# A change to a kernel

A Trainium2 kernel in raw Bass. Each change is traced through the code before it is run; then its result is given, and at the end why.

## The inputs

From the reference program:

~~~python
D_MODEL = 1024
BATCH = 1
SEQ = 512
DEPTH = 1
PLE_DIM = 256
HEAD_DIM = 64
D_CONF = 3 * D_MODEL // 8
D_SHORT = 3 * D_MODEL // 8
D_POOL = D_MODEL - D_CONF - D_SHORT
D_IN = 2 * D_CONF + 3 * D_SHORT + D_POOL
IN_SPLITS = tuple(int(v) for v in np.cumsum([D_CONF, D_CONF, D_SHORT, D_SHORT, D_SHORT]))
CONF_KERNEL = 31
SHORT_KERNEL = 3
POOL_WINDOWS = (2, 4, 8, 16)
N_POOL_GROUPS = len(POOL_WINDOWS)
POOL_GROUP = D_POOL // N_POOL_GROUPS
N_EXPERTS = 32
TOP_K = 4
D_EXPERT = D_MODEL
SWIGLU_LIMIT = 7.0
SWIGLU_ALPHA = 1.702
MOE_BLOCK = 128
LN_EPS = 1e-5
DEEPNORM_ALPHA = float((2 * DEPTH) ** 0.25)
DEEPNORM_BETA = float((8 * DEPTH) ** -0.25)
CTX_LEN = 256
GRID_W = 64
CHUNK = 64
EPS = 1e-6
A_HEADS = 8
A_DK = 128
A_DV = 128
A_CONV = 3
B_HEADS = 8
B_DK = 128
B_DV = 128
P_HEADS = 8
P_NKEYS = 128
P_EXPERTS = P_NKEYS * P_NKEYS
P_TOPK = 16
P_DQ = 128
P_BLOCK = 128
A_QKV = A_HEADS * (2 * A_DK + A_DV)
A_GATE = A_HEADS * A_DV
A_AB = 4 * A_HEADS
def setup_inputs(seed=0):
    out = dict(first_inputs(seed))
    for name, value in second_inputs(seed + 1).items():
        if name != "x":
            out[name + "_2"] = value
    return out
def setup_inputs(seed=0):
    import zlib
    import numpy as np
    out = dict(_drawn_inputs(seed))
    spreads = {}
    factors = {'conv_a_b': 3.426,
     'ln_a_b': 4.742,
     'router_b': 3.22,
     'b_gate_up': 8.0,
     'b_down': 6.585,
     'ln2_b': 2.712,
     'ctx_2': 6.857,
     'c_ctx_2': 8.0,
     'b_ada_2': 4.49,
     'norm1_w_2': 8.0,
     'a_log_2': 3.041,
     'gdn_norm_w_2': 8.0,
     'lb_logits_2': 8.0,
     'hg_norm_w_2': 8.0,
     'norm2_w_2': 8.0,
     'w_query_2': 8.0,
     'sub_keys_2': 8.0,
     'expert_u_2': 8.0,
     'expert_v_2': 8.0,
     'final_norm_w_2': 2.96}
    for name, (base, spread) in spreads.items():
        noise = np.random.default_rng([zlib.crc32(name.encode()), seed]).standard_normal(out[name].shape)
        drawn = base * np.exp(spread * noise) if base else spread * noise
        out[name] = __import__('jax').numpy.asarray(drawn.astype(out[name].dtype))
    for name, factor in factors.items():
        out[name] = (out[name] * factor).astype(out[name].dtype)
    return out
~~~

## The kernel

This version passes the check below. Parts that the changes do not touch are left out, as marked.

~~~python
from contextlib import ExitStack
import concourse.bass as bass
import numpy as np
from concourse import mybir
F32 = mybir.dt.float32
F32R = mybir.dt.float32r
U32 = mybir.dt.uint32
I32 = mybir.dt.int32
ACT = mybir.ActivationFunctionType
ALU = mybir.AluOpType
AX = mybir.AxisListType
P = 128
# ... lines 13 to 22 left out
        self.eng, self.sem = eng, sem
# ... lines 24 to 50 left out
def need(eng, sem, value):
    if not isinstance(value, int) or value > 0:
        eng.wait_ge(sem, value)
# ... lines 54 to 74 left out
    def sem(self, name):
        self.sems.append(self.nc.alloc_semaphore(f"{self.phase}_{name}"))
        return self.sems[-1]
    def block(self):
        return self.ctx.enter_context(self.nc.Block())
class Projection:
    SLOTS = 4
    def __init__(self, s, name, w, first, tiles, moving, psum, split=False):
# ... lines 83 to 91 left out
        self.products = s.sem(name + "_products")
        self.taken = s.sem(name + "_taken")
        assert tiles % self.SLOTS == 0
    def loads(self, eng, after=None):
        def body(i):
            for n in range(self.SLOTS):
                need(eng, self.products, (i - 1) * self.SLOTS + n + 1)
# ... lines 99 to 104 left out
    def multiply(self, pe):
        def body(i):
            for n in range(self.SLOTS):
# ... lines 108 to 119 left out
                last.then_inc(self.products, 1)
# ... lines 121 to 129 left out
    def take(self, eng, copy):
        def body(i):
            for n in range(self.SLOTS):
                eng.wait_ge(self.products, i * self.SLOTS + n + 1)
# ... lines 134 to 137 left out
        self.sem, self.names, self.done, self.waited = sem, names, 0, {}
# ... lines 139 to 150 left out
        self.sem, self.names, self.at = sem, names, 0
# ... lines 152 to 172 left out
class Modulation:
    def __init__(self, s, w, blocks, bank, turn, silu_c, mod, b_ada, two, ready):
# ... lines 175 to 179 left out
        self.products, self.taken, self.turned, self.added = (s.sem(f"ada_{n}") for n in ("products", "taken", "turned", "added"))
    def load(self, sp, i):
        need(sp, self.products, i - 1)
        sp.dma_start(self.slots[i % 2][:], self.w[self.blocks[i]]).then_inc(self.loaded[i % 2], 16)
    def multiply(self, pe, i):
# ... lines 185 to 189 left out
        last.then_inc(self.products, 1)
    def take(self, act, i):
        act.wait_ge(self.products, i + 1)
# ... lines 193 to 205 left out
def mixer_phase(nc, d):
    ORDER = (0, 3, 1, 4, 2, 5, 15, 16, 9, 12, 10, 13, 11, 14, 6, 7, 8)
    SLOTS = 4
    with Scope(nc, "mix") as s:
# ... lines 210 to 236 left out
        names = ("small_loaded", "padding_zeroed", "ramp_ready", "x_loaded", "products", "taken", "pool_products", "mean_a", "var_a",
                 "squared_a", "rooted_a", "gated_a", "silu_made", "out_products", "mean_1", "squared_1", "var_1", "rooted_1", "normed_1",
                 "dve_steps", "rows_cleared", "mod_stored", "h_stored")
        (loads, zeroed, ramp, x_loaded, products, taken, pool_products, mean_a, var_a, squared_a, rooted_a, gated_a, silu_made,
# ... lines 241 to 249 left out
        def _(v):
# ... lines 251 to 279 left out
            for m in range(2):
                summed = o.mark(v.tensor_copy(psums[:, m, 1, 16:], z[:, 15 + m]))
            src = 1
            for g, w in enumerate(WINDOWS):
                h, dst, part, m = w // 2, 1 - src, slice(64 * (g % 2), 64 * (g % 2) + 64), g // 2
                tap(2, 15 + 4 * g)
                v.wait_ge(dve, summed)
                summed = o.mark(v.tensor_tensor(psums[:, :, dst, body], psums[:, :, src, body], psums[:, :, src, 16 - h:16 - h + SEQ], ALU.add))
                tap(2, 16 + 4 * g)
                v.wait_ge(dve, summed)
# ... lines 290 to 337 left out
        def _(sp):
            def load_in(n):
                need(sp, products, n - SLOTS + 1)
# ... lines 341 to 362 left out
        def _(pool):
# ... lines 364 to 391 left out
            for n, part in enumerate(clear):
                pool.wait_ge(products, min(n + 1, IN))
# ... lines 394 to 396 left out
        def _(pe):
            pe.wait_ge(x_loaded, 16 * DC)
            for n in range(IN):
# ... lines 400 to 403 left out
                last.then_inc(products, 1)
# ... lines 405 to 447 left out
        def _(act):
            def evict(n):
                act.wait_ge(products, n + 1)
# ... lines 451 to 491 left out
def route_phase(nc, d):
    with Scope(nc, "route") as s:
# ... lines 494 to 503 left out
        before = s.sb("before", [P, P])
# ... lines 505 to 539 left out
        scattered, stored, stored2 = s.sem("rows_scattered"), s.sem("small_stored"), s.sem("rest_stored")
# ... lines 541 to 633 left out
        def _(pool):
# ... lines 635 to 650 left out
            for t in range(TT):
                for k in range(TOP):
                    pool.indirect_dma_start(out=d["rows"], out_offset=bass.IndirectOffsetOnAxis(ap=desti[:, t, k:k + 1], axis=0),
                                            in_=htok[:, t, :], in_offset=None).then_inc(scattered, 16)
            pool.wait_ge(scattered, 16 * TT * TOP)
# ... lines 656 to 738 left out
        made, bias_cut = s.sem("consts_made"), s.sem("bias_cut")
# ... lines 740 to 1070 left out
def combine_phase(nc, d):
    with Scope(nc, "combine") as s:
# ... lines 1073 to 1095 left out
        small, rest_loaded, ctx_loaded, dest_loaded = (s.sem(n) for n in (
            "small_loaded", "rest_loaded", "context_loaded", "dest_loaded"))
        gathered = [s.sem(f"rows_gathered{t}") for t in range(TT)]
        made, dve, rooted, swapped, taken, squared, stored = (s.sem(n) for n in (
            "made", "dve_steps", "rooted", "swapped", "taken", "squared", "stored"))
# ... lines 1101 to 1107 left out
        def _(v):
# ... lines 1109 to 1124 left out
            v.wait_ge(rooted, 1)
# ... lines 1126 to 1134 left out
            v.wait_ge(rooted, 4)
# ... lines 1136 to 1163 left out
        def _(pool):
# ... lines 1165 to 1174 left out
            for t in range(TT):
                for k in range(TOP):
                    pool.indirect_dma_start(out=got[:, t, k], out_offset=None, in_=d["expert_rows"],
                                            in_offset=bass.IndirectOffsetOnAxis(ap=dest[:, t, k:k + 1], axis=0)).then_inc(gathered[t], 16)
        @block.tensor
        def _(pe):
# ... lines 1181 to 1189 left out
            for c in range(DC):
                pe.wait_ge(squared, c + 1)
# ... lines 1192 to 1197 left out
        def _(act):
# ... lines 1199 to 1203 left out
            act.activation(rstd[:], rstd[:], ACT.Sqrt).then_inc(rooted, 1)
# ... lines 1205 to 1207 left out
            for c in range(DC):
                act.wait_ge(taken, c + 1)
                need(act, swapped, DC + c - 1 if c > 1 else 0)
                act.activation(sq[:, c % 2], xT[:, c], ACT.Square).then_inc(squared, 1)
            act.wait_ge(swapped, 2 * DC)
            act.activation(root[:, 0:SEQ], sumx[:], ACT.Ln, scale=1.0 / D, bias=eps[:]).then_inc(rooted, 1)
            act.activation(root[:, SEQ:], sumc[:], ACT.Ln, scale=1.0 / D, bias=eps[:]).then_inc(rooted, 1)
            act.wait_ge(rooted, 3)
            act.activation(root[:], root[:], ACT.Exp, scale=-0.5).then_inc(rooted, 1)
# ... lines 1217 to 1222 left out
HEADS = 8
# ... lines 1224 to 1230 left out
def input_phase(nc, d):
    with Scope(nc, "zin") as s:
# ... lines 1233 to 1290 left out
        def _(act):
# ... lines 1292 to 1297 left out
            for tile in range(BOTH):
                i, n = tile // 4, tile % 4
                act.wait_ge(both.products, tile + 1)
# ... lines 1301 to 1304 left out
            for tile in range(ONLY):
                i, n = tile // 4, tile % 4
                act.wait_ge(only.products, tile + 1)
# ... lines 1308 to 1323 left out
def delta_phase(nc, d):
# ... lines 1325 to 1327 left out
    LAST = LEVELS - 1
    with Scope(nc, "gdn") as s:
# ... lines 1330 to 1366 left out
        small, made, stored, pre_v, pre_a, pre_t, grow_stored = (s.sem(n) for n in (
            "small_loaded", "made", "stored", "setup_dve", "setup_act", "setup_pe", "grow_stored"))
# ... lines 1369 to 1384 left out
        products = lambda l, g: [] if l < 1 else [f"wt_{g}"] if l > LAST else [f"u{l}_{g}"] * (l < LAST) + [f"ut{l}_{g}"]
        levels_pe = []
        for l in range(1, LEVELS + 1):
            for g, before in ((0, (l - 1, 2)), (1, (l, 0)), (2, (l, 1))):
                levels_pe += [f"t{l}_{g}" if l <= LAST else f"u_{g}"] + products(*before)
# ... lines 1390 to 2004 left out
def scan_phase(nc, d):
# ... lines 2006 to 2012 left out
    with Scope(nc, "gla") as s:
# ... lines 2014 to 2038 left out
        small, made, stored, lbs = s.sem("small_loaded"), s.sem("made"), s.sem("stored"), s.sem("bounds")
# ... lines 2040 to 2274 left out
        def _(ve):
# ... lines 2276 to 2340 left out
            def gated(h):
# ... lines 2342 to 2346 left out
            for p in PERIODS:
# ... lines 2348 to 2351 left out
                if head(p - 2):
                    gated(p - 2)
# ... lines 2354 to 2366 left out
def merge_phase(nc, d, th, tl, tok):
    TILES, SLOTS = 3 * DC, 4
    with Scope(nc, "merge") as s:
# ... lines 2370 to 2385 left out
        names = ("x2_loaded", "small_loaded", "made", "sigs", "w_high", "w_low", "products", "taken", "oa_high", "oa_low", "ob_high", "ob_low",
                 "merged", "merged_high", "merged_low", "scale_made", "squared", "summed", "rooted", "scaled", "t_made", "t_high", "t_low",
                 "turned", "tok_made", "stored")
        (x2_l, small, made, sigs, w_high, w_low, products, taken, oa_high, oa_low, ob_high, ob_low, merged, merged_high, merged_low,
         scale_made, squared, summed, rooted, scaled, t_made, t_high, t_low, turned, tok_made, stored) = (s.sem(n) for n in names)
        block = s.block()
        @block.vector
        def _(v):
# ... lines 2394 to 2407 left out
            for n in range(DC):
                v.wait_ge(products, n + 1)
# ... lines 2410 to 2414 left out
            for n in range(DC):
                k = DC + n
                v.wait_ge(products, k + 1)
# ... lines 2418 to 2425 left out
            for n in range(DC):
                k = 2 * DC + n
                v.wait_ge(products, k + 1)
# ... lines 2429 to 2432 left out
            v.wait_ge(rooted, 2)
# ... lines 2434 to 2478 left out
        def _(pe):
            def sum_of(c):
                pe.wait_ge(squared, c + 1)
                pe.matmul(total[:], ones[:], sq[:, c % 2], start=c == 0, stop=c == DC - 1).then_inc(summed, 1)
            for k in range(TILES):
                pe.wait_ge(w_low, k + 1)
                need(pe, taken, k - 3)
                ready, xh, xl = ((oa_low, mh, ml), (ob_low, th, tl), (merged_low, mh, ml))[k // DC]
                for c in range(DC):
                    if k % DC == 0:
                        pe.wait_ge(ready, c + 1)
                    one = slice(c * P, (c + 1) * P)
                    last = split_matmul(pe, bank[k % 4][:], (high[:, k % SLOTS, one], low_part[:, k % SLOTS, one]),
                                        (xh[:, c], xl[:, c]), start=c == 0, stop=c == DC - 1)
                last.then_inc(products, 1)
                if k == 2 * DC:
                    pe.wait_ge(made, 4)
                if k > 2 * DC:
                    sum_of(k - 2 * DC - 1)
            sum_of(DC - 1)
            for c in range(DC):
                pe.wait_ge(t_made, c + 1)
                last = pe.transpose(turn[c // 4][:, c % 4 * P:(c % 4 + 1) * P], t[:, c, SEQ - P:SEQ], ident[:])
                if c % 4 == 3:
                    last.then_inc(turned, 1)
        @block.scalar
        def _(act):
            def cut(k):
                act.wait_ge(w_l[k % SLOTS], 16 * (k // SLOTS + 1))
                need(act, products, k - SLOTS + 1)
                act.activation(high[:, k % SLOTS], raw[:, k % SLOTS], ACT.Copy).then_inc(w_high, 1)
            def sigmoid(n):
                act.activation(mg[:, n], mg[:, n], ACT.Sigmoid).then_inc(sigs, 1)
            cut(0)
            for c in range(DC):
                act.wait_ge(oa_l[c // 2], 16)
                act.activation(mh[:, c], oa[:, c], ACT.Copy).then_inc(oa_high, 1)
            for k in range(1, 4):
                cut(k)
            act.wait_ge(mg_l[0], 16)
            for n in range(DC):
                sigmoid(n)
            act.wait_ge(ob_l, 16)
            for n in range(DC):
                if n == 2:
                    act.wait_ge(mg_l[1], 16)
                if n > 1:
                    sigmoid(DC + n - 2)
                cut(n + 4)
                act.activation(th[:, n], ob[:, n], ACT.Copy).then_inc(ob_high, 1)
            sigmoid(2 * DC - 2)
            sigmoid(2 * DC - 1)
            for n in range(DC):
                cut(DC + n + 4)
                if n == 0:
                    act.wait_ge(products, DC)
                act.wait_ge(merged, n + 1)
                act.activation(mh[:, n], mg[:, n], ACT.Copy).then_inc(merged_high, 1)
            for n in range(DC):
                if 2 * DC + n + 4 < TILES:
                    cut(2 * DC + n + 4)
                act.wait_ge(taken, 2 * DC + n + 1)
                need(act, summed, n - 1)
                act.activation(sq[:, n % 2], x3[:, n], ACT.Square).then_inc(squared, 1)
            act.wait_ge(made, 4)
            act.wait_ge(summed, DC)
            act.activation(root[:], total[:], ACT.Ln, scale=1.0 / D, bias=eps[:]).then_inc(rooted, 1)
            act.wait_ge(rooted, 1)
            act.activation(root[:], root[:], ACT.Exp, scale=-0.5).then_inc(rooted, 1)
            for c in range(DC):
                act.wait_ge(scaled, c + 1)
                act.activation(t[:, c], t[:, c], ACT.Identity, bias=mod[:, SH2 + c, 0:1]).then_inc(t_made, 1)
                act.wait_ge(t_made, c + 1)
                act.activation(th[:, c], t[:, c], ACT.Copy).then_inc(t_high, 1)
            for n in range(2):
                act.wait_ge(turned, n + 1)
                act.activation(tok[:, n * 512:(n + 1) * 512], turn[n][:], ACT.Copy).then_inc(tok_made, 1)
            act.wait_ge(tok_made, 2)
KEYS, TOPK = 128, 16
LOW = -3e38
PEER_KEYS = 128
def peer_phase(nc, d, th, tl, tok):
    U1, PER = 12, 14
# ... lines 2562 to 2568 stand in the diff
        hh, hl = (s.sb(n, [P, 4, DENSE], F32R) for n in ("hidden_high", "hidden_low"))
        gel = s.sb("gelu", [P, STORES, DENSE])
        early = s.sb("early", [P, 10 * DENSE])
        shared = s.sb("shared", [P, 2 * DC * SEQ])
        top = s.sb("top", [P, TT, 2, TOPK])
        topi = s.sb("topi", [P, TT, 2, TOPK], U32)
        topf = s.sb("topf", [P, TT, 2, TOPK])
        best = s.sb("best", [P, TT, TOPK])
        besti = s.sb("besti", [P, TT, TOPK], U32)
        pos = s.sb("pos", [P, 2, TT, TOPK], U32)
        posf = s.sb("posf", [P, 2, TT, TOPK])
        negmax, esum = s.sb("negmax", [P, TT]), s.sb("esum", [P, TT])
        eg = s.sb("eg", [P, TT, TOPK])
        ramp = s.sb("ramp", [P, TOPK])
        tick, eps = s.sb("tick", [P, 1]), s.sb("eps", [P, 1])
        ident, ones = s.sb("ident", [P, P]), s.sb("ones", [P, P])
        token = s.sb("token", [P, TT])
        key1, key2, again = (s.sb(n, [P, TT, TOPK]) for n in ("key1", "key2", "again"))
        pair, gate = (s.sb(n, [P, TT, HEADS * TOPK]) for n in ("pair", "gate"))
        whole_gate = s.sb("whole_gate", [P, TD, HEADS * TOPK])
        cell = s.sb("cell", [P, TD, HEADS * TOPK], U32)
        mod, wf = s.sb("mod", [P, 6 * DC, 2]), s.sb("wf", [P, DC])
        expert = s.sb("expert", [P, HEADS * TOPK], U32)
        y = s.sb("y", [P, D])
        dots, acts = s.sb("dots", [P, HEADS * TOPK]), s.sb("acts", [P, HEADS * TOPK])
        ring = s.sb("ring", [P, RING, D])
        gated_tiles = early[:, 0:10 * DENSE].rearrange("p (a t) -> p a t", t=DENSE)
        hid, gates, prod = gated_tiles[:, 0:4], gated_tiles[:, 4:8], gated_tiles[:, 8:10]
        whole = shared[:].rearrange("p (a t) -> p a t", t=SEQ)
        keys = whole[:, 0:4].rearrange("p a t -> p (a t)").rearrange("p (h k) -> p h k", k=KEYS)
        qs = whole[:, 4:6]
        rest = whole[:, 6:8].rearrange("p a t -> p (a t)").rearrange("p (t c k) -> p t c k", t=TT, c=2)
        cand, cand2 = (whole[:, 8 + 2 * n:10 + 2 * n].rearrange("p a t -> p (a t)").rearrange("p (t k) -> p t k", t=TT) for n in range(2))
        is_at = whole[:, 12:16].rearrange("p a t -> p (a t)").rearrange("p (c k a) -> p c k a", c=2, a=TOPK)
        x3, out = whole[:, 0:DC], whole[:, DC:2 * DC]
        root = early[:, 0:SEQ]
        sq = [early[:, SEQ * (n + 1):SEQ * (n + 2)] for n in range(2)]
        bank = [s.ps(f"bank{n}", [P, SEQ]) for n in range(8)]
        score = [bank[4 + c][:].rearrange("p (t k) -> p t k", t=TT) for c in range(2)]
        unit_l = [s.sem(f"unit_loaded{n}") for n in range(4)]
        hid_stored = [s.sem(f"hidden_stored{n}") for n in range(STORES)]
# ... lines 2610 to 2618 stand in the diff
        n2 = lambda name: [f"{name}{t}{c}" for t, c in R]
        n1 = lambda name: [f"{name}{t}" for t in range(TT)]
        V = Marks(s.sem("dve_steps"), ["t0"] + n2("m") + ["t1"] + n2("i") + n2("r") + ["t2"] + n2("n") + ["t3"] + n2("j") + n1("cand") + ["t4"] + n1("bm")
                  + ["t5"] + n1("bi") + n1("br") + ["t6"] + n1("bn") + ["t7"] + n1("bj")
                  + ["negmax", "pos0", "pos1", "posf", "topf"] + [f"{n}{c}" for c in range(2) for n in ("is", "at", "e")]
                  + ["pair", "inv", "cell", "expert", "gates"])
        D2 = Marks(s.sem("dve_doubles"), [f"{n}{t}" for t in range(TD) for n in ("same", "their", "sum")] + ["whole"])
        A = Marks(s.sem("act_steps"), n1("exp"))
        T = Marks(s.sem("pe_steps"), ["scores"])
        block = s.block()
        at = {}
        flat = lambda a: a.rearrange("p c e -> p (c e)")
        is_query = lambda k: k < LATER and k % PER < 2
        u_tile = lambda k: k // PER * U1 + k % PER - 2 if k < LATER else U1 * HEADS + k - LATER
        head = lambda h: slice(h * TOPK, (h + 1) * TOPK)
        place_v = lambda j: EARLY + j + min((j + 1) // 2, HEADS * TOPK - EARLY)
        place_u = lambda j: j if j < EARLY else place_v(2 * (j - EARLY)) + 1
        beside_u = lambda k: min(max(2 * (k - VBASE + BESIDE_U // 2), 0), BESIDE_U)
        beside_v = lambda m: BESIDE_U + m * (2 * HEADS * TOPK - BESIDE_U) // PEER_KEYS
        dotted = lambda h: place_u((h + 1) * TOPK - 1)
        @block.vector
        def _(v):
            def low(k):
                slot = k % 4
                v.wait_ge(cut_high, k + 1)
                v.tensor_tensor(low_part[:, slot], raw[:, slot], high[:, slot].bitcast(F32), ALU.subtract).then_inc(cut_low, 1)
            v.wait_ge(made, 7)
            low_at = {"next": 0}
            def next_low():
                low(low_at["next"])
                low_at["next"] += 1
            for k in range(5):
                next_low()
            def step(name, h, last):
                V.after(v, last, h)
                V.mark(name, h, v.tensor_tensor(tick[:], tick[:], tick[:], ALU.add))
            for h in range(HEADS):
                T.after(v, "scores", h)
                lo, hi = slice(0, 8), slice(8, 16)
                A.after(v, f"exp{TT - 1}", h - 1)
                V.after(v, "gates", h - 1)
                V.mark("t0", h, v.tensor_tensor(tick[:], tick[:], tick[:], ALU.add))
                for t, c in R:
                    V.mark(f"m{t}{c}", h, v.max(top[:, t, c, lo], score[c][:, t]))
                next_low()
                step("t1", h, f"m{TT - 1}1")
                for t, c in R:
                    V.mark(f"i{t}{c}", h, v.max_index(topi[:, t, c, lo], top[:, t, c, lo], score[c][:, t]))
                next_low()
                for t, c in R:
                    V.mark(f"r{t}{c}", h, v.match_replace(rest[:, t, c], top[:, t, c, lo], score[c][:, t], LOW))
                next_low()
                step("t2", h, f"r{TT - 1}1")
                for t, c in R:
                    V.mark(f"n{t}{c}", h, v.max(top[:, t, c, hi], rest[:, t, c]))
                next_low()
                step("t3", h, f"n{TT - 1}1")
                for t, c in R:
                    V.mark(f"j{t}{c}", h, v.max_index(topi[:, t, c, hi], top[:, t, c, hi], rest[:, t, c]))
                next_low()
                for t in range(TT):
                    V.mark(f"cand{t}", h, v.tensor_tensor(cand[:, t].rearrange("p (a b) -> p a b", b=TOPK),
                                                          top[:, t, 0].unsqueeze(2).to_broadcast([P, TOPK, TOPK]),
                                                          top[:, t, 1].unsqueeze(1).to_broadcast([P, TOPK, TOPK]), ALU.add))
                next_low()
                step("t4", h, f"cand{TT - 1}")
                for t in range(TT):
                    V.mark(f"bm{t}", h, v.max(best[:, t, lo], cand[:, t]))
                step("t5", h, f"bm{TT - 1}")
                for t in range(TT):
                    V.mark(f"bi{t}", h, v.max_index(besti[:, t, lo], best[:, t, lo], cand[:, t]))
                next_low()
                for t in range(TT):
                    V.mark(f"br{t}", h, v.match_replace(cand2[:, t], best[:, t, lo], cand[:, t], LOW))
                next_low()
                step("t6", h, f"br{TT - 1}")
                for t in range(TT):
                    V.mark(f"bn{t}", h, v.max(best[:, t, hi], cand2[:, t]))
                step("t7", h, f"bn{TT - 1}")
                for t in range(TT):
# ... lines 2699 to 2723 left out
                V.mark("cell", h, v.scalar_tensor_tensor(cell[:, :, head(h)], pair[:, 0:TD, head(h)], float(DENSE),
                                                         token[:, 0:TD].unsqueeze(2).to_broadcast([P, TD, TOPK]), ALU.mult, ALU.add))
                V.mark("expert", h, v.tensor_copy(expert[:, head(h)], pair[:, TD, head(h)]))
                V.mark("gates", h, v.tensor_tensor(gate[:, :, head(h)], eg[:], esum[:].unsqueeze(2).to_broadcast([P, TT, TOPK]), ALU.mult))
                next_low()
                if h:
# ... lines 2730 to 2732 left out
                    for t in range(TD):
# ... lines 2734 to 2742 left out
                    D2.mark("whole", h - 1, v.tensor_tensor(whole_gate[:, :, head(h)], again[:, 0:TD], gate[:, 0:TD, head(h)], ALU.add))
# ... lines 2744 to 2747 left out
            def gating(m):
# ... lines 2749 to 2752 left out
                v.tensor_tensor(prod[:, m % 2], hid[:, slot], gates[:, slot], ALU.mult).then_inc(gated, 1)
# ... lines 2754 to 2757 left out
                n = place_u(j)
                v.wait_ge(gathered[n % RING], 16 * (n // RING + 1))
                v.scalar_tensor_tensor(ring[:, n % RING], ring[:, n % RING], 1.0, tok[:], ALU.mult, ALU.mult,
                                       accum_out=dots[:, j:j + 1]).then_inc(used, 1)
            def weigh(h):
                v.wait_ge(acted, h + 1)
                v.tensor_tensor(acts[:, head(h)], acts[:, head(h)], gate[:, TD, head(h)], ALU.mult).then_inc(weighed, 1)
            def row(j):
                n = place_v(j)
                v.wait_ge(weighed, j // TOPK + 1)
                v.wait_ge(gathered[n % RING], 16 * (n // RING + 1))
                v.wait_ge(used, n)
                if j:
                    v.scalar_tensor_tensor(y[:], ring[:, n % RING], acts[:, j:j + 1], y[:], ALU.mult, ALU.add).then_inc(used, 1)
                else:
                    v.tensor_scalar(y[:], ring[:, n % RING], acts[:, j:j + 1], None, ALU.mult).then_inc(used, 1)
            def turn(n):
                i, part = divmod(n - EARLY, 3)
                if n < EARLY:
                    dot(n)
                elif i >= HEADS * TOPK - EARLY:
                    row(n - HEADS * TOPK)
                elif part == 1:
                    dot(EARLY + i)
                else:
                    row(2 * i + part // 2)
            for k in range(LATER + 5, VBASE + 2):
                low(k)
                for n in range(beside_u(k - 1), beside_u(k)):
                    turn(n)
            gating(0)
            gating(1)
            low_hidden(0)
            gating(2)
            low_hidden(1)
            for m in range(PEER_KEYS):
                if VBASE + 2 + m < LAST:
                    low(VBASE + 2 + m)
                if m + 2 < PEER_KEYS:
                    low_hidden(m + 2)
                if m + 3 < PEER_KEYS:
                    gating(m + 3)
                for h in range(HEADS):
                    if beside_v(m - 4) <= max(dotted(h), beside_v(0)) < beside_v(m - 3):
                        weigh(h)
                for n in range(beside_v(m), beside_v(m + 1)):
                    turn(n)
            o = Order(v, dve)
            v.wait_ge(x_l, 16)
            v.wait_ge(small, 32)
            v.wait_ge(products, LAST)
            v.wait_ge(y_turned, 1)
            for c in range(DC):
                o.mark(v.scalar_tensor_tensor(x3[:, c], bank[c][:], mod[:, G2 + c, 0:1], x3[:, c], ALU.mult, ALU.add))
            v.wait_ge(rooted, 2)
            for c in range(DC):
                o.mark(v.scalar_tensor_tensor(out[:, c], x3[:, c], wf[:, c:c + 1], root, ALU.mult, ALU.mult))
            at["out"] = o.now()
        @block.sync
        def _(sp):
            def source(k):
                if is_query(k):
                    return flat(d["w_query_2"][k // PER * 2 + k % PER])
                return flat(d["expert_u_2"][u_tile(k)]) if k < VBASE else d["expert_v_2"][k - VBASE]
            def load(k):
                need(sp, cut_low, k - 3)
                sp.dma_start(raw[:, k % 4], source(k)).then_inc(unit_l[k % 4], 16)
            def store_u(k):
                m = u_tile(k)
                sp.wait_ge(taken, k + 1)
                sp.dma_start(d["hidden"][m], gel[:, m % STORES]).then_inc(hid_stored[m % STORES], 16)
            def load_gated(m):
                need(sp, gated, m - 3)
                sp.dma_start(gates[:, m % 4], d["gate_matrix"][m]).then_inc(gates_l[m % 4], 16)
                sp.wait_ge(hid_stored[m % STORES], 16 * (m // STORES + 1))
                sp.dma_start(hid[:, m % 4], d["hidden"][m]).then_inc(hid_l[m % 4], 16)
            for k in range(LAST):
                load(k)
                if k == 1:
                    sp.dma_start(keys, d["keysT"]).then_inc(k_l, 16)
# ... lines 2838 to 2844 stand in the diff
                    load_gated(k - VBASE)
                if k == VBASE + 8:
                    V.after(sp, "gates", HEADS - 1)
                    sp.dma_start(x3, d["x3T"]).then_inc(x_l, 16)
                    sp.dma_start(mod[:], d["mod"]).then_inc(small, 16)
                    sp.dma_start(wf[:], d["final_norm_w_2"]).then_inc(small, 16)
            for c in range(DC):
                sp.wait_ge(dve, at["out"] - DC + c + 1)
                sp.dma_start(d["outT"][c], out[:, c]).then_inc(stored, 16)
            sp.wait_ge(stored, 16 * DC)
        @block.gpsimd
        def _(pool):
            pool.memset(ident[:], 0.0).then_inc(made, 1)
            pool.iota(ramp[:], [[1, TOPK]], base=0, channel_multiplier=0, allow_small_or_imprecise_dtypes=True).then_inc(made, 1)
            pool.iota(token[:], [[P, TT]], base=0, channel_multiplier=1, allow_small_or_imprecise_dtypes=True).then_inc(made, 1)
            pool.memset(tick[:], 0.0).then_inc(made, 1)
            pool.memset(ones[:], 1.0).then_inc(made, 1)
            pool.memset(eps[:], RMS_EPS).then_inc(made, 1)
            pool.wait_ge(made, 6)
            pool.affine_select(out=ident[:], in_=ident[:], compare_op=ALU.not_equal, fill=1.0, base=0,
                               pattern=[[-1, P]], channel_multiplier=1).then_inc(made, 1)
# ... lines 2866 to 2874 stand in the diff
                                        in_offset=bass.IndirectOffsetOnAxis(ap=expert[:, j:j + 1], axis=0)).then_inc(gathered[n % RING], 16)
            u_rows = d["expert_u_rows"]
            v_rows = d["expert_v_2"].rearrange("a b c -> (a b) c")
# ... lines 2878 to 2884 stand in the diff
            for j in range(EARLY):
                gather(u_rows, j, place_u(j))
            for j in range(HEADS * TOPK):
                gather(v_rows, j, place_v(j))
                if j % 2 == 0 and EARLY + j // 2 < HEADS * TOPK:
                    gather(u_rows, EARLY + j // 2, place_u(EARLY + j // 2))
        @block.tensor
        def _(pe):
            def unit(k):
                slot, n = k % 4, SEQ if is_query(k) else DENSE
                pe.wait_ge(cut_low, k + 1)
                need(pe, taken, k - 3)
                for c in range(DC):
                    part = slice(c * P, (c + 1) * P)
                    last = split_matmul(pe, bank[slot][:, 0:n], (high[:, slot, part], low_part[:, slot, part]),
                                        (th[:, c, 0:n], tl[:, c, 0:n]), start=c == 0, stop=c == DC - 1)
                last.then_inc(products, 1)
            pe.wait_ge(made, 7)
            for k in range(VBASE):
                if k < LATER and k % PER == 3:
                    h = k // PER
                    if h == 0:
                        pe.wait_ge(k_l, 16)
                    pe.wait_ge(taken, h * PER + 2)
                    V.after(pe, f"r{TT - 1}1", h - 1)
                    for t, c in ((t, c) for c in range(2) for t in range(TT)):
                        last = pe.matmul(score[c][:, t], qs[:, c, t * P:(t + 1) * P], keys[:, h * 2 + c], start=True, stop=True)
                    T.mark("scores", h, last)
                unit(k)
            V.after(pe, f"r{TT - 1}1", HEADS - 1)
            for m in range(PEER_KEYS):
                k = VBASE + m
                slot = k % 4
                pe.wait_ge(cut_low, k + 1)
                pe.wait_ge(hid_low, m + 1)
                for c in (4, 5, 6, 7, 0, 1, 2, 3):
                    if m == 0 and c == 0:
                        pe.wait_ge(taken, VBASE)
                    part = slice(c * P, (c + 1) * P)
                    last = split_matmul(pe, bank[c][:, 0:DENSE], (high[:, slot, part], low_part[:, slot, part]), (hh[:, m % 4], hl[:, m % 4]),
                                        start=m == 0, stop=m == PEER_KEYS - 1)
                last.then_inc(products, 1)
            pe.wait_ge(used, 2 * HEADS * TOPK)
            for c in range(DC):
                last = pe.transpose(bank[c][:, DENSE:SEQ], y[:, c * P:(c + 1) * P], ident[:])
            last.then_inc(y_turned, 1)
            for c in range(DC):
                pe.wait_ge(squared, c + 1)
                pe.matmul(bank[0][:], ones[:], sq[c % 2], start=c == 0, stop=c == DC - 1).then_inc(summed, 1)
        @block.scalar
        def _(act):
            def cut(k):
                act.wait_ge(unit_l[k % 4], 16 * (k // 4 + 1))
                need(act, products, k - 3)
                act.activation(high[:, k % 4], raw[:, k % 4], ACT.Copy).then_inc(cut_high, 1)
            def take(k):
                act.wait_ge(products, k + 1)
                if is_query(k):
                    T.after(act, "scores", k // PER - 1)
                    act.activation(qs[:, k % PER], bank[k % 4][:], ACT.Copy).then_inc(taken, 1)
                else:
                    m = u_tile(k)
                    need(act, hid_stored[m % STORES], 16 * (m // STORES))
                    act.activation(gel[:, m % STORES], bank[k % 4][:, 0:DENSE], ACT.Gelu).then_inc(taken, 1)
            for k in range(3):
                cut(k)
            def exps(h):
                V.after(act, "negmax", h)
                for t in range(TT):
                    A.mark(f"exp{t}", h, act.activation(eg[:, t], best[:, t], ACT.Exp, bias=negmax[:, t:t + 1], accum_out=esum[:, t:t + 1]))
            def gelu(h):
                act.wait_ge(used, place_u((h + 1) * TOPK - 1) + 1)
                act.activation(acts[:, head(h)], dots[:, head(h)], ACT.Gelu).then_inc(acted, 1)
            def high_hidden(m):
                act.wait_ge(gated, m + 1)
                if m >= 4:
                    act.wait_ge(products, VBASE - 3 + m)
                act.activation(hh[:, m % 4], prod[:, m % 2], ACT.Copy).then_inc(hid_high, 1)
            for k in range(VBASE):
                if k == VBASE - 1:
# ... lines 2965 to 2978 left out
            for c in range(DC):
                act.wait_ge(dve, c + 1)
                need(act, summed, c - 1)
                act.activation(sq[c % 2], x3[:, c], ACT.Square).then_inc(squared, 1)
            act.wait_ge(summed, DC)
            act.activation(root, bank[0][:], ACT.Ln, scale=1.0 / D, bias=eps[:]).then_inc(rooted, 1)
            act.wait_ge(rooted, 1)
            act.activation(root, root, ACT.Exp, scale=-0.5).then_inc(rooted, 1)
# ... lines 2987 to 3058 left out
~~~

## The check

Each version is built for the chip and then run in the instruction-level simulator with its race detector on. The run must end, and the outputs must be finite and agree with the reference within bounds. A version can fail by a data race, a semaphore race, a deadlock, NaN or inf, wrong values, a read of memory that it has not written, or a refusal by the build. The simulator fills memory that was never written with NaN and refuses most reads of bytes that still belong to an earlier tile. The race detector takes semaphore waits and drains, with what follows from them, as order. Queue order serves between TensorE's matmuls and transposes, except in the row-tile case below; on another engine it does not order a compute instruction's write after an earlier compute instruction's read, whatever the distance. It also counts as data races, when nothing orders them, two engines on one PSUM bank and 32-partition quadrant, reads included; two matmuls from different row tiles of one tiling mode into one bank and quadrant; and two Pool instructions in which different Q7 cores both read or both write the same 16 partitions, the cores being counted from each operand's start partition. A wait on an engine's compute instruction covers its earlier compute instructions. Most reads of SBUF or PSUM bytes last written under another tensor's name are refused, padding included.

## Change 1, to the kernel above

~~~diff
--- before.py
+++ after.py
@@ -2562,7 +2562,7 @@
     LATER, VBASE, LAST = PER * HEADS, 2 * HEADS + PEER_KEYS, 2 * HEADS + 2 * PEER_KEYS
     TD = DENSE // P
     RING, EARLY, BESIDE_U = 6, 5 * TOPK, 40
-    STORES = 4
+    STORES, IN_FLIGHT = 4, 2
     with Scope(nc, "peer") as s:
         raw = s.sb("raw", [P, 4, D])
         high, low_part = (s.sb(n, [P, 4, D], F32R) for n in ("high", "low"))
@@ -2610,9 +2610,10 @@
         hid_l = [s.sem(f"hidden_loaded{n}") for n in range(4)]
         gates_l = [s.sem(f"gates_loaded{n}") for n in range(4)]
         names = ("keys_loaded", "made", "unit_high", "unit_low", "products", "taken",
-                 "scattered", "gated", "hidden_high", "hidden_low", "x3_loaded", "small_loaded", "dve_last", "squared", "summed", "rooted", "out_stored")
-        (k_l, made, cut_high, cut_low, products, taken, scattered,
+                 "gated", "hidden_high", "hidden_low", "x3_loaded", "small_loaded", "dve_last", "squared", "summed", "rooted", "out_stored")
+        (k_l, made, cut_high, cut_low, products, taken,
          gated, hid_high, hid_low, x_l, small, dve, squared, summed, rooted, stored) = (s.sem(n) for n in names)
+        scattered = [s.sem(f"scattered{n}") for n in range(IN_FLIGHT)]
         gathered = [s.sem(f"rows_gathered{n}") for n in range(RING)]
         used, acted, weighed, y_turned = (s.sem(n) for n in ("rows_used", "acted", "weighed", "y_turned"))
         R = [(t, c) for t in range(TT) for c in range(2)]
@@ -2838,7 +2839,8 @@
                 if 4 <= k < VBASE + 4 and not is_query(k - 4):
                     store_u(k - 4)
                 if k == VBASE + 2:
-                    sp.wait_ge(scattered, 16 * HEADS * TOPK * TD)
+                    for n in range(IN_FLIGHT):
+                        sp.wait_ge(scattered[n], 16 * HEADS * TOPK * TD // IN_FLIGHT)
                     for m in range(4):
                         load_gated(m)
                 if k >= VBASE + 4:
@@ -2866,9 +2868,11 @@
             cells = d["gate_matrix"].rearrange("m e t -> (m e t)").unsqueeze(1)
             def scatter(h, k, t):
                 source = whole_gate if h else gate
+                n = (h * TOPK + k) * TD + t
+                need(pool, scattered[n % IN_FLIGHT], 16 * (n // IN_FLIGHT))
                 at_cell = bass.IndirectOffsetOnAxis(ap=cell[:, t, h * TOPK + k:h * TOPK + k + 1], axis=0)
                 pool.indirect_dma_start(out=cells, out_offset=at_cell, in_=source[:, t, h * TOPK + k:h * TOPK + k + 1],
-                                        in_offset=None).then_inc(scattered, 16)
+                                        in_offset=None).then_inc(scattered[n % IN_FLIGHT], 16)
             def gather(rows, j, n):
                 need(pool, used, n - RING + 1)
                 pool.indirect_dma_start(out=ring[:, n % RING], out_offset=None, in_=rows,
@@ -2878,7 +2882,8 @@
             for h in range(HEADS):
                 V.after(pool, "gates", h)
                 D2.after(pool, "whole", h - 1)
-                need(pool, scattered, 16 * TOPK * TD * h)
+                for n in range(IN_FLIGHT):
+                    need(pool, scattered[n], 16 * TOPK * TD * h // IN_FLIGHT)
                 for k in range(TOPK):
                     for t in range(TD):
                         scatter(h, k, t)
~~~

### Trace

1. The hunks, in order.
 - Hunk 1: `STORES, IN_FLIGHT = 4, 2` adds a constant before the peer scope opens.
 - Hunk 2: drops `"scattered"` from `names` and from the unpacking, and makes `scattered` a list of two semaphores.
 - Hunk 3: the sync engine, at `k == VBASE + 2`, waits on both semaphores instead of one before it loads `gate_matrix`.
 - Hunk 4: `scatter` computes a running index `n`, waits on `scattered[n % 2]` for `16 * (n // 2)`, and increments that semaphore.
 - Hunk 5: the head-boundary wait on the Pool queue is split over the two semaphores.
 - No tensor, PSUM bank, shape or matmul is altered.

2. Hunk 1. `IN_FLIGHT` is a local of `peer_phase`, bound before `with Scope(nc, "peer") as s:`. Its readers are the list comprehension, `sp`, `scatter` and `pool`, all later and nested. `STORES` keeps 4, so `gel`, `hid_stored` and `m % STORES` are unchanged.

3. Hunk 2, the unpacking. Could a name shift by one? The new strings are keys_loaded, made, unit_high, unit_low, products, taken, gated, hidden_high, hidden_low, x3_loaded, small_loaded, dve_last, squared, summed, rooted, out_stored: 16. The targets are k_l, made, cut_high, cut_low, products, taken, gated, hid_high, hid_low, x_l, small, dve, squared, summed, rooted, stored: 16. `"gated"` meets `gated` in seventh place and the rest line up.

4. Semaphore budget. The peer phase lists 4 groups of four (16), 16 names, 2 scattered, 6 gathered, 4 for `used` and its companions, and 4 for the marks: 48, one more than before. The Trainium skill's overview gives 256 per NeuronCore. The names `scattered0` and `scattered1` get the phase prefix in `sem`, and no other printed peer name matches. Both go through `s.sem`, so they are appended to `sems` like the others.

5. The value of `TD`. `TD = DENSE // P`, and the line that sets DENSE is not printed. The transpose `bank[c][:, DENSE:SEQ]` receives `y[:, c * P:(c + 1) * P]` turned, which is 128 columns, so DENSE is 512 − 128 = 384 and `TD` is 3. Total scatters are 8 · 16 · 3 = 384, and 48 per head.

6. Hunk 4, first trips. The loop is `for k in range(TOPK): for t in range(TD)`, and `n = (h * TOPK + k) * TD + t` follows exactly that order.
 - h=0, k=0, t=0: n=0, semaphore 0, wait 0, which `need` skips.
 - t=1: n=1, semaphore 1, wait 0, skipped.
 - t=2: n=2, semaphore 0, wait 16, met only by scatter 0.
 - k=1, t=0: n=3, semaphore 1, wait 16, met only by scatter 1.
 
 So each trip waits for its own semaphore's predecessor. A middle trip, h=3, k=5, t=1: n = 53·3+1 = 160, semaphore 0, wait 1280 = 16·80; scatters 0, 2, ..., 158 are 80. The last, h=7, k=15, t=2: n = 127·3+2 = 383, semaphore 1, wait 16·191 = 3056; scatters 1, 3, ..., 381 are 191. No count is out of reach.

7. Can different increments meet a wait? The Trainium skill's DMA page warns that two DMAs in flight on one semaphore can fill each other's counts. Here scatter n is issued only after semaphore n % 2 holds 16 from every earlier scatter on it, so one semaphore never has two in flight. The wait for 16·(n//2) needs the full sum of all increments issued there. That is stricter than before, when 48 scatters shared one semaphore and only the total was awaited.

8. Hunk 5. At head h, 48h scatters have been issued; 48 is even, so each semaphore has 24h. The wait is `16 * TOPK * TD * h // IN_FLIGHT` = 16·16·3·h/2 = 384h, and 24h · 16 = 384h. At h=0 it is 0 and skipped. At h=1 it is 384 on each, at h=7 it is 2688 on each. Integer division leaves no remainder. The old property is preserved: every scatter of earlier heads has landed before a later head writes a cell that an earlier head may have written with a partial gate.

9. Hunk 3. The sync wait is 16·8·16·3//2 = 3072 on each; 192 scatters each give 3072. Both are awaited before `load_gated(0)`, the first printed read of `d["gate_matrix"]` in this phase. Would one semaphore alone leave half the scatters open? The loop `for n in range(IN_FLIGHT)` covers both, so none is open. Later `load_gated` calls stand behind that point in the sync queue. The new `n` in `sp` is read by none of its helpers.

10. Name capture on Pool. `n` in `scatter` is local to that function; `n` in `gather` is a parameter; the loop `n` in the Pool body is used only for the wait. `at_cell` and the source slice are unchanged.

11. Deadlock. The new waits stand on Pool, and are met by DMAs that Pool itself issued earlier. A scatter whose descriptors are issued needs no other engine to complete. Pool's outer waits are as before: `V.after(pool, "gates", h)` and `D2.after(pool, "whole", h - 1)`. For `whole` index 6 the vector engine marks at h=7. Are Pool's gathers delayed into a cycle? They come after all scatters, while the vector loop over heads reaches its last `gates` without any gathered row in the printed lines: `turn` is first called after that loop. The sync engine blocks at k = VBASE+2 with loads up to VBASE+1 issued; the vector calls that stand before the gating loop use `low(k)` only up to VBASE+1, and `gating(0)` needs the load that this wait releases. Scatters need neither, so no cycle forms.

12. Accesses. Sources `gate`/`whole_gate` and index `cell` are written per head in columns `head(h)`; the scatters read those columns after the marks. Lengthening the time of a read matters only if these columns are rewritten. The printed writes of `cell`, `gate` and `whole_gate` go to `head(h)` of their own head, and no column returns. Within a head, the two scatters in flight are a subset of the 48 formerly allowed, so no new unordered pair of writes appears.

13. Leftover uses of the scalar `scattered`. In the printed peer lines it was used by the sync wait, `scatter` and the head wait, all three changed. The peer lines left out are marked as untouched and cannot be checked. The `scattered` of `route_phase` is another local.

14. Weighing. The unpacking matches, all counts divide exactly, each semaphore has one DMA in flight, and the final reader waits on both. The riskiest new access is the first `gate_matrix` load after the split, closed by `sp.wait_ge(scattered[n], 16 * HEADS * TOPK * TD // IN_FLIGHT)` over both values of `n`. The change only adds order and costs Pool time. The forecast is a pass.

Verdict before the run: it passes the check (chance of passing: 96 in 100).

### Result

The version passed the check. It also gave the right result on a Trainium2 chip.

## Why change 1 passed

A near version failed with a semaphore race:

~~~text
SemaphoreRace: Pool (I-19196) waits for semaphore $122 peer_scattered >= 16, which can be met by Pool (I-19190) (incremented it to 16) and also by Pool (I-19193) (incremented it to 32): on hardware the wait may pass after either.
~~~

From that version to this one:

~~~diff
--- before.py
+++ after.py
@@ -2611,7 +2611,8 @@
         gates_l = [s.sem(f"gates_loaded{n}") for n in range(4)]
         names = ("keys_loaded", "made", "unit_high", "unit_low", "products", "taken",
-                 "scattered", "gated", "hidden_high", "hidden_low", "x3_loaded", "small_loaded", "dve_last", "squared", "summed", "rooted", "out_stored")
-        (k_l, made, cut_high, cut_low, products, taken, scattered,
+                 "gated", "hidden_high", "hidden_low", "x3_loaded", "small_loaded", "dve_last", "squared", "summed", "rooted", "out_stored")
+        (k_l, made, cut_high, cut_low, products, taken,
          gated, hid_high, hid_low, x_l, small, dve, squared, summed, rooted, stored) = (s.sem(n) for n in names)
+        scattered = [s.sem(f"scattered{n}") for n in range(IN_FLIGHT)]
         gathered = [s.sem(f"rows_gathered{n}") for n in range(RING)]
         used, acted, weighed, y_turned = (s.sem(n) for n in ("rows_used", "acted", "weighed", "y_turned"))
@@ -2839,5 +2840,6 @@
                     store_u(k - 4)
                 if k == VBASE + 2:
-                    sp.wait_ge(scattered, 16 * HEADS * TOPK * TD)
+                    for n in range(IN_FLIGHT):
+                        sp.wait_ge(scattered[n], 16 * HEADS * TOPK * TD // IN_FLIGHT)
                     for m in range(4):
                         load_gated(m)
@@ -2866,9 +2868,10 @@
             cells = d["gate_matrix"].rearrange("m e t -> (m e t)").unsqueeze(1)
             def scatter(h, k, t):
-                need(pool, scattered, 16 * ((h * TOPK + k) * TD + t - IN_FLIGHT + 1))
                 source = whole_gate if h else gate
+                n = (h * TOPK + k) * TD + t
+                need(pool, scattered[n % IN_FLIGHT], 16 * (n // IN_FLIGHT))
                 at_cell = bass.IndirectOffsetOnAxis(ap=cell[:, t, h * TOPK + k:h * TOPK + k + 1], axis=0)
                 pool.indirect_dma_start(out=cells, out_offset=at_cell, in_=source[:, t, h * TOPK + k:h * TOPK + k + 1],
-                                        in_offset=None).then_inc(scattered, 16)
+                                        in_offset=None).then_inc(scattered[n % IN_FLIGHT], 16)
             def gather(rows, j, n):
                 need(pool, used, n - RING + 1)
@@ -2880,5 +2883,6 @@
                 V.after(pool, "gates", h)
                 D2.after(pool, "whole", h - 1)
-                need(pool, scattered, 16 * TOPK * TD * h)
+                for n in range(IN_FLIGHT):
+                    need(pool, scattered[n], 16 * TOPK * TD * h // IN_FLIGHT)
                 for k in range(TOPK):
                     for t in range(TD):
~~~

The place most easily broken is the throttle in front of each scatter, `need(pool, scattered[n % IN_FLIGHT], 16 * (n // IN_FLIGHT))`. With two semaphores, scatter n is issued only after every earlier scatter on its own semaphore has added its full 16. So no semaphore ever has two scatters in flight, and each value is met by one set of increments.

The near version kept one semaphore and waited for `16 * ((h * TOPK + k) * TD + t - IN_FLIGHT + 1)`. Before scatter 2 that value is 16, with scatters 0 and 1 both in flight. The message names that wait and two increments able to meet it: to 16, and to 32.

The rule is on the DMA skill page: one semaphore per in-flight slot, because increments of two DMAs in flight can fill each other's count. The message reports the same.

The other waits still cover everything: 384h on each semaphore at a head, and 3072 on each before `load_gated`, which is 192 scatters of 16.

In the near version the ambiguous wait only limited how many scatters were in flight. Its head wait and final wait took the whole total, so damage to the data on a chip is unlikely; not run.

The trace in hindsight. The forecast was right, and by the real cause. Steps 6 and 7 decided it: each semaphore has one scatter in flight and every wait is for the full sum issued on it. Step 11 is false where it says the sync engine blocks "with loads up to VBASE+1 issued": `load(k)` comes before the wait in the same trip, so the load of VBASE+2 is issued too. Its conclusion that no cycle forms stands. These counts hold: 16 names for 16 targets, 48 semaphores, 384 scatters, 1280, 3056, 384h and 3072. TD = 3 in step 5 was inferred, since the line setting DENSE is left out. The pass leaves no deadlock open.

To carry over. When a change limits how many DMAs are in flight, check that each increment a partial-count wait does not count is ordered after that wait or after the increments it counts, and that the split totals still add up to everything the later reader needs.
